# A change to a kernel

A Trainium2 kernel in Tile for eight cores. Each change is traced through the code before it is run; then its result is given, and at the end why.

## The inputs

From the reference program:

~~~python
D_MODEL = 1024
BATCH = 1
SEQ = 512
DEPTH = 2
CHUNK = 64
HEAD_DIM = 64
QBLOCK = 128
ROPE_THETA = 10000.0
EPS = 1e-6
NEG = -1e30
A_HEADS = 8
IDX_HEADS = 4
IDX_DIM = 64
IDX_TOPK_MAX = 256
B_HEADS = 8
B_PAST_CHUNKS = 8
B_REL_CLIP = 256
C_HEADS = 8
D_HEADS = 8
D_KV_HEADS = 2
D_GROUP = D_HEADS // D_KV_HEADS
D_WINDOW = 128
D_WINDOW_CHUNKS = -(-D_WINDOW // CHUNK)
D_FF = 2816
CONV_WIDTH = 3
N_EVEN = (DEPTH + 1) // 2
N_ODD = DEPTH // 2
EVEN_SPLITS = (A_HEADS * HEAD_DIM, A_HEADS * HEAD_DIM, A_HEADS * HEAD_DIM,
               IDX_HEADS * IDX_DIM, IDX_DIM, IDX_HEADS,
               B_HEADS * HEAD_DIM, B_HEADS * HEAD_DIM, B_HEADS * HEAD_DIM)
ODD_SPLITS = (C_HEADS * HEAD_DIM, C_HEADS * HEAD_DIM, C_HEADS * HEAD_DIM, C_HEADS,
              D_HEADS * HEAD_DIM, D_KV_HEADS * HEAD_DIM, D_KV_HEADS * HEAD_DIM)
EVEN_IN = sum(EVEN_SPLITS)
ODD_IN = sum(ODD_SPLITS)
EVEN_OUT = (A_HEADS + B_HEADS) * HEAD_DIM
_drawn_inputs = setup_float32
def setup_float32(seed: int = 0) -> dict:
    key = jax.random.key(0)
    ks = jax.random.split(key, 17)
    f32 = jnp.float32
    nrm = lambda k, shape, s: jax.random.normal(k, shape, f32) * s
    return {
        'x': nrm(ks[0], (BATCH, SEQ, D_MODEL), 1.0),
        'norm_mix_g': 1.0 + nrm(ks[1], (DEPTH, D_MODEL), 0.1),
        'norm_ffn_g': 1.0 + nrm(ks[2], (DEPTH, D_MODEL), 0.1),
        'norm_out_g': 1.0 + nrm(ks[3], (D_MODEL,), 0.1),
        'even_w_in': nrm(ks[4], (N_EVEN, D_MODEL, EVEN_IN), D_MODEL ** -0.5),
        'even_w_out': nrm(ks[5], (N_EVEN, EVEN_OUT, D_MODEL), EVEN_OUT ** -0.5),
        'idx_k_ln_g': 1.0 + nrm(ks[6], (N_EVEN, IDX_DIM), 0.1),
        'idx_k_ln_b': nrm(ks[7], (N_EVEN, IDX_DIM), 0.02),
        'rel_bias': nrm(ks[8], (N_EVEN, B_HEADS, 2 * B_REL_CLIP + 1), 0.5),
        'odd_w_in': nrm(ks[9], (N_ODD, D_MODEL, ODD_IN), D_MODEL ** -0.5),
        'odd_w_out': nrm(ks[10], (N_ODD, ODD_OUT, D_MODEL), ODD_OUT ** -0.5),
        'forget_b': jax.random.uniform(ks[11], (N_ODD, C_HEADS), f32, 1.0, 5.0),
        'sinks': nrm(ks[12], (N_ODD, D_HEADS), 1.0),
        'ffn_w_up': nrm(ks[13], (DEPTH, D_MODEL, 2 * D_FF), D_MODEL ** -0.5),
        'ffn_conv_w': nrm(ks[14], (DEPTH, CONV_WIDTH, 2 * D_FF), CONV_WIDTH ** -0.5),
        'ffn_conv_b': nrm(ks[15], (DEPTH, 2 * D_FF), 0.02),
        'ffn_w_down': nrm(ks[16], (DEPTH, D_FF, D_MODEL), D_FF ** -0.5),
    }
def setup_float32(seed=0):
    import zlib
    import numpy as np
    out = dict(_drawn_inputs(seed))
    spreads = {}
    factors = {'idx_k_ln_b': 4.264, 'sinks': 8.0}
    for name, (base, spread) in spreads.items():
        noise = np.random.default_rng([zlib.crc32(name.encode()), seed]).standard_normal(out[name].shape)
        drawn = base * np.exp(spread * noise) if base else spread * noise
        out[name] = jnp.asarray(drawn.astype(out[name].dtype))
    for name, factor in factors.items():
        out[name] = (out[name] * factor).astype(out[name].dtype)
    return out
def setup_inputs():
    return {k: jnp.asarray(v).astype(jnp.bfloat16) for k, v in setup_float32(0).items()}
~~~

## The kernel

This version passes the check below. Parts that the changes do not touch are left out, as marked.

~~~python
import numpy as np
import ml_dtypes
from concourse import mybir, bass
BF = mybir.dt.bfloat16
F32 = mybir.dt.float32
AF = mybir.ActivationFunctionType
ALU = mybir.AluOpType
AX = mybir.AxisListType
RG = [list(range(8))]
NEG = -1e30
EPS = 1e-6
FP = 118
STAG = 5
WAIT0 = 6
WAIT1 = 2
MASKWAIT = 1
PE_G = True
PE_U = True
def input_shard_spec():
    c = ("core_a", "core_b", "hbm")
    return {
        "norm_ffn_g": (None, c),
        "even_w_out": (None, None, c),
        "odd_w_out": (None, None, c),
        "ffn_w_down": (None, None, c),
        "forget_b": (None, c),
        "sinks": (None, c),
        "rel_bias": (None, c, None),
    }
def _tables():
    inv = 1.0 / (10000.0 ** (np.arange(0, 64, 2, dtype=np.float32) / 64))
    ang = np.arange(512, dtype=np.float32)[:, None] * inv[None, :]
    c, s = np.cos(ang), np.sin(ang)
    return np.concatenate([c, c, -s, s], axis=1).astype(np.float32)
def kernel(tc, ins, outs):
    nc = tc.nc
# ... lines 37 to 42 left out
    p = np.arange(128)
    ident_np = np.eye(128, dtype=np.float32)
    tri_np = (p[:, None] <= p[None, :]).astype(np.float32)
    causal_np = np.where(p[None, :] <= p[:, None], 0.0, NEG).astype(np.float32)
# ... lines 47 to 56 left out
    with (
        tc.sbuf_pool(name="wt", bufs=1) as wt,
        tc.sbuf_pool(name="gx", bufs=1) as gx,
        tc.sbuf_pool(name="wk", bufs=2) as wk,
        tc.sbuf_pool(name="sm", bufs=4) as sm,
        tc.psum_pool(name="psum", bufs=8) as psp,
        tc.tile_pool(name="dr", bufs=1, space=bass.MemoryType.DRAM) as dr,
    ):
        maskG = gx.tile([128, 3, 512], BF, name="maskG")
        yG = [gx.tile([128, 8, 128], BF, name=f"yG{b}") for b in range(4)]
        Gx = [[gx.tile([128, 8, 65], F32, name=f"G{b}{i}") for i in range(2)] for b in range(4)]
        aG = [gx.tile([128, 8, 3, 128], BF, name=f"aG{b}") for b in range(4)]
        allg = [maskG[:]] + [t[:] for t in yG] + [t[:] for g in Gx for t in g] + [t[0:FP] for t in aG]
        with tc.collective(replica_groups=RG, shared_outs=allg, sems=33) as cc:
            body(locals())
def body(v):
    tc, nc, ins, out, pid, cc = (v[k] for k in ("tc", "nc", "ins", "out", "pid", "cc"))
    wt, wk, sm, psp, dr = (v[k] for k in ("wt", "wk", "sm", "psp", "dr"))
    maskG, yG, Gx, aG = (v[k] for k in ("maskG", "yG", "Gx", "aG"))
    rope_d, adm_d, cbf_d, tri_d, ropeb_d = (v[k] for k in ("rope_d", "adm_d", "cbf_d", "tri_d", "ropeb_d"))
    dma = nc.sync.dma_start
    nsem = [0]
    def gather(dst, src, pattern, **sizes):
        s = cc.sems[nsem[0]]
        nsem[0] += 1
        inc = cc.remote_dma_broadcast_einops(dst, src, remote_sem=s, repeat=pattern, sizes=sizes or None)
        cc.wait_inc(s, inc, acquire=[dst])
    ixc = tc.sbuf_pool(name="ix", bufs=1)
    ix = ixc.__enter__()
    xpc = tc.sbuf_pool(name="xp", bufs=1)
    xp = xpc.__enter__()
    xt = xp.tile([128, 4, 1024], BF, name="xt")
    cbf = wt.tile([128, 896], BF, name="cbf")
    gv = wt.tile([12, 128], BF, name="gv")
# ... lines 91 to 99 left out
    rdram = dr.tile([1, 768], BF, name="rdram")
    adma(out=rdram[0:1, 0:513], in_=ins["rel_bias"][0])
    adma(out=rdram[0:1, 513:768].rearrange("o (i u) -> o i u", u=1), in_=bass.AP(ins["rel_bias"], 512, [[513, 1], [0, 255], [1, 1]]))
    wi0 = ix.tile([128, 8, 324], BF, name="wi0")
    dma(out=wi0[:], in_=ins["even_w_in"][0][:, 1536:1860].rearrange("(a p) d -> p a d", p=128))
    lnr = ix.tile([128, 2, 64], BF, name="lnr")
# ... lines 106 to 108 left out
    tC = ix.tile(B4, F32, name="tC")
    tD = ix.tile(B4, F32, name="tD")
    rope = ix.tile([128, 4, 128], F32, name="rope")
    dma(out=rope[:], in_=rope_d[:, :].rearrange("(b p) d -> p b d", p=128))
    ropeq = ix.tile([48, 128], F32, name="ropeq")
    adm = ix.tile([128, 256], BF, name="adm")
    nc.gpsimd.memset(adm[:], 0.0)
    gvo = wt.tile([4, 128], BF, name="gvo")
    dma(out=gvo[0:1, :], in_=ins["norm_mix_g"][1:2, bass.ds(pid * 128, 128)])
# ... lines 118 to 122 left out
    win = [wt.tile([128, 8, 384], BF, name="win0"), wt.tile([128, 8, 385], BF, name="win1")]
    def load_cols(dst, src, off):
        n = dst.shape[-1]
        dma(out=dst, in_=src[:, bass.ds(off, n)].rearrange("(a p) d -> p a d", p=128))
    ropeb = wt.tile([128, 4, 128], BF, name="ropeb")
    dma(out=ropeb[:], in_=ropeb_d[:, :].rearrange("(b p) d -> p b d", p=128))
    dma(out=cbf[:, 128:896], in_=cbf_d[:, 128:896])
    cv = wt.tile([16, 354], BF, name="cv")
# ... lines 131 to 136 left out
    xo = wt.tile([128, 4, 128], BF, name="xo")
    dma(out=xo[:], in_=ins["x"][0][:, bass.ds(pid * 128, 128)].rearrange("(b p) d -> p b d", p=128))
    toep = wt.tile([128, 512], BF, name="toep")
    dma(out=toep[:], in_=bass.AP(rdram[:].tensor, rdram[:].offset + 129, [[1, 128], [1, 512]]))
    wup, wdn = [None, None], [None, None]
    def load_out(name, t):
        src = ins[name][0]
        dma(out=t[0:64], in_=src[0:512, :].rearrange("(a p) d -> p a d", p=64))
        dma(out=t[64:128], in_=src[512:1024, :].rearrange("(a p) d -> p a d", p=64))
    def load_up(l, pool):
        wup[l] = pool.tile([128, 8, 2, 354], BF, name=f"wup{l}")
        nc.gpsimd.memset(wup[l][:, :, :, 352:354], 0.0)
        for g in range(2):
            dma(out=wup[l][:, :, g, 0:352], in_=ins["ffn_w_up"][l][:, bass.ds(pid * 352 + 2816 * g, 352)].rearrange("(a p) d -> p a d", p=128))
    def load_dn(l, pool):
        wdn[l] = pool.tile([128, 8, 3, 128], BF, name=f"wdn{l}")
        src = ins["ffn_w_down"][l].rearrange("(r f) d -> r f d", r=8)
        for r in range(8):
            dma(out=wdn[l][0:117, r], in_=src[r, 0:351, :].rearrange("(p m) d -> p m d", m=3))
        dma(out=wdn[l][117:118, :, 0, :], in_=src[:, 351:352, :].rearrange("r o d -> o r d"))
    wout = [wt.tile([128, 8, 128], BF, name=f"wout{l}") for l in range(2)]
# ... lines 158 to 165 left out
    fb = wt.tile([128, 1], BF, name="fb")
    dma(out=fb[:], in_=bass.AP(ins["forget_b"], 0, [[0, 128], [1, 1]]))
    sk = wt.tile([1, 1], BF, name="sk")
    dma(out=sk[:], in_=ins["sinks"][:, :])
    tri = wt.tile([128, 128], F32, name="tri")
# ... lines 171 to 174 left out
    onesb = wt.tile([128, 128], BF, name="onesb")
    nc.vector.memset(onesb[:], 1.0)
    mhalf = wt.tile([128, 4], F32, name="mhalf")
    nc.vector.memset(mhalf[:], -0.5)
    onesf = wt.tile([128, 128], F32, name="onesf")
    nc.vector.memset(onesf[:], 1.0)
    tpx = psp.tile([128, 1024], BF, name="tp", tag="ps")
    nc.tensor.transpose(tpx[:, 0:8], gv[0:8, :], cbf[0:8, 0:8])
    gcol = wt.tile([128, 8], F32, name="gcol")
    nc.vector.tensor_scalar(out=gcol[:], in0=tpx[:, 0:8], scalar1=32.0, scalar2=None, op0=ALU.mult)
    G0 = wt.tile([128, 4, 8, 128], BF, name="G0")
    ss0 = wt.tile([128, 4], F32, name="ss0")
    rs0 = wt.tile([128, 4], F32, name="rs0")
    hqa = wt.tile([128, 8, 48], BF, name="hqa")
    for b in range(4):
        tp = psp.tile([128, 1024], BF, name="tp", tag="ps")
# ... lines 191 to 199 left out
    for b in range(4):
        junk = wk.tile([128, 1024], BF, name="ob")
# ... lines 202 to 212 left out
    def rope_ops(eng, dst, x, tab, shape, name, dt):
        A = (xq if dt == F32 else wk).tile([128] + shape, dt, name=name + "A")[:x.shape[0]]
        B = (xq if dt == F32 else wk).tile([128] + shape, dt, name=name + "B")[:x.shape[0]]
        bc = lambda t, n: t.unsqueeze(1).to_broadcast([x.shape[0], shape[0], n])
        eng.tensor_tensor(out=A, in0=x, in1=bc(tab[:, 0:64], 64), op=ALU.mult)
        eng.tensor_tensor(out=B[:, :, 0:32], in0=x[:, :, 32:64], in1=bc(tab[:, 64:96], 32), op=ALU.mult)
        eng.tensor_tensor(out=B[:, :, 32:64], in0=x[:, :, 0:32], in1=bc(tab[:, 96:128], 32), op=ALU.mult)
        eng.tensor_tensor(out=dst, in0=A, in1=B, op=ALU.add)
    def emit_index():
        pki = psp.tile([128, 512], F32, name="pm", tag="ps")
# ... lines 223 to 225 left out
        pq = psp.tile([128, 512], F32, name="pm", tag="ps")
        for a in range(8):
            nc.tensor.matmul(pq[0:48, 0:324], lhsT=hqa[:, a, :], rhs=wi0[:, a, :], start=(a == 0), stop=(a == 7))
        tpc = psp.tile([128, 1024], BF, name="tp", tag="ps")
# ... lines 230 to 232 left out
        ksum = sm.tile([128, 4], F32, name="ksum")
        nc.vector.tensor_reduce(out=ksum[:], in_=pk3, axis=AX.X, op=ALU.add)
        kc = ix.tile(B4, F32, name="kc")
        nc.vector.scalar_tensor_tensor(out=kc[:], in0=ksum[:].unsqueeze(2).to_broadcast(B4), scalar=-1.0 / 64, in1=pk3, op0=ALU.mult, op1=ALU.add)
        ksq = ix.tile(B4, F32, name="ksq")
        kg = ix.tile(B4, F32, name="kg")
# ... lines 239 to 241 left out
        kB = ix.tile(B4, F32, name="kB")
        pool.tensor_tensor(out=kB[:, :, lo], in0=kg[:, :, hi], in1=rope[:, :, 64:96], op=ALU.mult)
        pool.tensor_tensor(out=kB[:, :, hi], in0=kg[:, :, lo], in1=rope[:, :, 96:128], op=ALU.mult)
        kA = ix.tile(B4, F32, name="kA")
        nc.vector.tensor_tensor(out=kA[:], in0=kg[:], in1=rope[:, :, 0:64], op=ALU.mult)
        nc.vector.tensor_scalar(out=ss0[:], in0=ss0[:], scalar1=1024 * EPS, scalar2=None, op0=ALU.add)
        ve = sm.tile([128, 4], F32, name="ve")
        kvar = sm.tile([128, 4], F32, name="kvar")
        nc.vector.tensor_reduce(out=kvar[:], in_=ksq[:], axis=AX.X, op=ALU.add)
        nc.vector.tensor_scalar(out=ve[:], in0=ss0[:], scalar1=EPS, scalar2=None, op0=ALU.mult)
        qib = xq.tile([48, 4, 64], BF, name="qib")
        rqA = xq.tile([48, 4, 64], F32, name="rqA")
        rqB = xq.tile([48, 4, 64], F32, name="rqB")
# ... lines 255 to 257 left out
        krs = sm.tile([128, 4], F32, name="krs")
# ... lines 259 to 265 left out
        wq = sm.tile([128, 4], F32, name="wq")
        pool.memset(wq[:], 0.0)
        kib = xq.tile(B4, BF, name="kib")
# ... lines 269 to 272 left out
        tpq = psp.tile([128, 1024], BF, name="tp", tag="ps")
        for i in range(4):
            nc.tensor.transpose(tpq[0:64, 48 * i:48 * i + 48], qib[:, i], cbf[0:48, 0:48])
        tpk = psp.tile([128, 1024], BF, name="tp", tag="ps")
        for b in range(4):
            nc.tensor.transpose(tpk[0:64, 128 * b:128 * b + 128], kib[:, b], ident)
        kiT = xq.tile([64, 512], BF, name="kiT")
        qiT = xq.tile([64, 4, 64], BF, name="qiT")
# ... lines 281 to 284 left out
        sc = xq.tile([128, 256], F32, name="score")
        for h in range(4):
            ps = psp.tile([128, 512], F32, name="pss", tag="ps")
            for u in range(2):
                nc.tensor.matmul(ps[64 * u:64 * u + 64, 0:256], lhsT=qiT[:, h, :], rhs=kiT[:, 256 * u:256 * u + 256], start=True, stop=True)
            rl = xq.tile([128, 256], F32, name="rl", bufs=2)
# ... lines 291 to 293 left out
    def topk(sc, kA):
        scw = xq.tile([128, 256], F32, name="scw")
        tv = xq.tile([128, 128], F32, name="tv")
        for it in range(16):
            src = sc if it == 0 else scw
            t8 = tv[:, 8 * it:8 * it + 8]
            nc.vector.max(out=t8, in_=src[:])
            yield
            if it < 15:
                nc.vector.match_replace(out=scw[:], in_to_replace=t8, in_values=src[:], imm_value=-3e38)
                yield
        hi_v = tv[64:128, :]
        rev = bass.AP(hi_v.tensor, hi_v.offset + 127, [list(hi_v.ap[0]), [-1, 128]])
        mm = xq.tile([64, 128], F32, name="mm")
        nc.vector.tensor_tensor(out=mm[:], in0=tv[0:64, :], in1=rev, op=ALU.max)
        yield
        thr = sm.tile([128, 1], F32, name="thr")
        nc.vector.tensor_reduce(out=thr[0:64], in_=mm[:], axis=AX.X, op=ALU.min)
        yield
        nc.vector.tensor_copy(out=thr[64:128], in_=thr[0:64])
        yield
        gt = kA[:].rearrange("p b d -> p (b d)")
        eq = xq.tile([128, 256], F32, name="eq")
        cg = sm.tile([128, 1], F32, name="cg")
        ce = sm.tile([128, 1], F32, name="ce")
        nc.vector.tensor_scalar(out=gt, in0=sc[:], scalar1=thr[:], scalar2=0.0, op0=ALU.is_gt, op1=ALU.add, accum_out=cg[:])
        nc.vector.tensor_scalar(out=eq[:], in0=sc[:], scalar1=thr[:], scalar2=0.0, op0=ALU.is_equal, op1=ALU.add, accum_out=ce[:])
        off = sm.tile([128, 1], F32, name="off")
        nc.vector.tensor_tensor(out=off[0:64], in0=cg[0:64], in1=cg[64:128], op=ALU.add)
        nc.vector.tensor_scalar(out=gt, in0=gt, scalar1=-NEG, scalar2=NEG, op0=ALU.mult, op1=ALU.add)
        nc.vector.tensor_tensor(out=off[64:128], in0=off[0:64], in1=ce[0:64], op=ALU.add)
        yield
        nc.vector.tensor_tensor_scan(out=scw[:], data0=eq[:], data1=eq[:], initial=off[:], op0=ALU.add, op1=ALU.bypass)
        yield
        nc.vector.scalar_tensor_tensor(out=eq[:], in0=scw[:], scalar=128.0, in1=eq[:], op0=ALU.is_le, op1=ALU.mult)
        yield
        mk = wt.tile([128, 256], BF, name="mk")
        nc.vector.scalar_tensor_tensor(out=mk[:], in0=eq[:], scalar=-NEG, in1=gt, op0=ALU.mult, op1=ALU.add)
        s_ = cc.sems[nsem[0]]
        nsem[0] += 1
        inc = 0
        for h in range(2):
            inc += cc.remote_dma_broadcast_einops(maskG[:, :, 256 * h:256 * h + 256], mk[64 * h:64 * h + 48, :], remote_sem=s_, repeat="R (b j) k -> S (R j) b k", sizes=dict(b=3))
        cc.wait_inc(s_, inc, acquire=[maskG[:]])
    def emit_hres():
        tpx = psp.tile([128, 1024], BF, name="tp", tag="ps")
        for b in range(4):
            nc.tensor.transpose(tpx[:, 128 * b:128 * b + 128], xo[:, b, :], ident)
        nc.tensor.transpose(tpx[:, 512:515], gvo[0:3, :], cbf[0:3, 0:3])
        nc.scalar.copy(out=hres[:], in_=tpx[:, 0:512])
        nc.scalar.activation(out=gown[:], in_=tpx[:, 512:515], func=AF.Copy, scale=32.0)
    hres = wt.tile([128, 512], F32, name="hres")
    gown = wt.tile([128, 3], F32, name="gown")
    cvT = wt.tile([128, 3, 16], F32, name="cvT")
    GS = [g for g, on in ((0, PE_G), (1, PE_U)) if on]
    diag = [wt.tile([128, max(len(GS), 1), 3, 4, FP], BF, name=f"diag{l}") for l in range(2)]
    def build_diag(l, eng):
        for gi, g in enumerate(GS):
            for m in range(3):
                for t in range(4):
                    r = (l * 3 + t) * 2 + g if t < 3 else 12 + 2 * l + g
                    eng.tensor_scalar(out=diag[l][0:FP, gi, m, t, :], in0=ident[0:FP, 0:FP], scalar1=cvT[0:FP, m, r:r + 1], scalar2=1.0, op0=ALU.mult, op1=ALU.mult)
                    yield
    qT = [wt.tile([128, 512], BF, name=f"qT{l}") for l in range(2)]
    kT = [wt.tile([128, 512], BF, name=f"kT{l}") for l in range(2)]
    qkv = [wt.tile([128, 4, 384], BF, name=f"qkv{l}") for l in range(2)]
    hs = [wt.tile([128, 6, 514], BF, name=f"hs{l}") for l in range(2)]
    for l in range(2):
        nc.gpsimd.memset(hs[l][:, :, 0:2], 0.0)
    nlf = wt.tile([128, 4], F32, name="nlf")
    nlfs = wt.tile([128, 4], F32, name="nlfs")
    negF = wt.tile([33, 512], BF, name="negF")
    nc.gpsimd.memset(negF[:], 0.0)
    def mm_in(l, b, G):
        ps = psp.tile([128, 512], F32, name="pm", tag="ps")
        N = 384 + l
        for a in range(8):
            nc.tensor.matmul(ps[:, 0:N], lhsT=G[:, a, 0:128], rhs=win[l][:, a, 0:N], start=(a == 0), stop=(a == 7))
        return ps
    def in_proj(l, b, G, rs):
        ps = mm_in(l, b, G)
        yield
        yield from pace(5)
        if l == 1:
            z = sm.tile([128, 1], F32, name="z")
            nc.vector.scalar_tensor_tensor(out=z[:], in0=ps[:, 384:385], scalar=rs, in1=fb[:], op0=ALU.mult, op1=ALU.add)
        nc.scalar.activation(out=qkv[l][:, b, :], in_=ps[:, 0:384], func=AF.Copy, scale=rs)
        yield
        if l == 1:
            mz = sm.tile([128, 1], F32, name="mz")
            nc.vector.tensor_scalar(out=mz[:], in0=z[:], scalar1=0.0, scalar2=None, op0=ALU.min)
            az = sm.tile([128, 1], F32, name="az")
            nc.scalar.activation(out=az[:], in_=z[:], func=AF.Abs)
            u = sm.tile([128, 1], F32, name="u")
            nc.scalar.activation(out=u[:], in_=az[:], func=AF.Exp, scale=-1.0)
            ln = sm.tile([128, 1], F32, name="ln")
            nc.scalar.activation(out=ln[:], in_=u[:], func=AF.Ln, bias=1.0)
        x = qkv[l][:, b, 0:256].rearrange("p (s h d) -> p s h d", s=2, h=2)[:, :, l, :]
        rope_ops(nc.vector if l else nc.gpsimd, x, x, ropeb[:, b, :], [2, 64], "rp", BF)
        yield
        if l == 0:
            yield from pace(2)
        tp = psp.tile([128, 1024], BF, name="tp", tag="ps")
        nc.tensor.transpose(tp[:, 0:128], qkv[l][:, b, 0:128], ident)
        nc.tensor.transpose(tp[:, 128:256], qkv[l][:, b, 128:256], ident)
        yield
        if l == 0:
            nc.scalar.activation(out=qT[l][:, 128 * b:128 * b + 128], in_=tp[:, 0:128], func=AF.Copy, scale=0.125)
        else:
            nc.vector.tensor_scalar(out=qT[l][:, 128 * b:128 * b + 128], in0=tp[:, 0:128], scalar1=0.125, scalar2=None, op0=ALU.mult)
        nc.scalar.copy(out=kT[l][:, 128 * b:128 * b + 128], in_=tp[:, 128:256])
        if l == 1:
            nc.vector.tensor_tensor(out=nlf[:, b:b + 1], in0=ln[:], in1=mz[:], op=ALU.subtract)
            yield
            pf = psp.tile([128, 512], F32, name="pa", tag="ps")
            if b:
                nc.tensor.matmul(pf[0:1, 0:128], lhsT=nlfs[:, b - 1:b], rhs=onesf[:], start=True, stop=False)
            nc.tensor.matmul(pf[0:1, 0:128], lhsT=nlf[:, b:b + 1], rhs=tri[:], start=(b == 0), stop=True)
            if b == 0:
                nc.vector.tensor_copy(out=nlfs[:, 0:1], in_=nlf[:, 0:1])
            else:
                nc.vector.tensor_tensor(out=nlfs[:, b:b + 1], in0=nlfs[:, b - 1:b], in1=nlf[:, b:b + 1], op=ALU.add)
            yield
            cols = slice(128 * b, 128 * b + 128)
            nc.vector.tensor_copy(out=negF[0:1, cols], in_=pf[0:1, 0:128])
            nc.vector.tensor_tensor(out=negF[32:33, cols], in0=pf[0:1, 0:128], in1=negF[0:1, cols], op=ALU.subtract)
        yield
    def scores(l, b, hd):
        s = psp.tile([128, 512], F32, name="pss", tag="ps")
        p0 = 64 * hd
        n = 128 * (b + 1)
        nx, k0 = n, 0
        qs = qT[l][p0:p0 + 64, 128 * b:128 * b + 128]
        if l == 0 and hd == 0:
            msk = chunkm if b == 0 else maskG[:, b - 1, 0:n]
            nc.tensor.matmul(s[:, 0:n], lhsT=qs, rhs=kT[l][p0:p0 + 64, 0:n], start=True, stop=False)
            nc.tensor.matmul(s[:, 0:n], lhsT=ident, rhs=msk, start=False, stop=True)
        elif l == 0:
            nc.tensor.matmul(s[:, 0:n], lhsT=qs, rhs=kT[l][p0:p0 + 64, 0:n], start=True, stop=False)
            for c in range(b + 1):
                d = b - c
                nc.tensor.matmul(s[:, 128 * c:128 * c + 128], lhsT=toep[:, 128 * d:128 * d + 128], rhs=anti, start=False, stop=(c == b))
        elif hd == 0:
            nc.tensor.matmul(s[:, 0:n], lhsT=qs, rhs=kT[l][p0:p0 + 64, 0:n], start=True, stop=False)
            nc.tensor.matmul(s[:, n - 128:n], lhsT=ident, rhs=causal, start=False, stop=False)
            nc.tensor.matmul(s[:, 0:n], lhsT=onesb[0:33, :], rhs=negF[:, 0:n], start=False, stop=True)
        else:
            k0 = max(b - 1, 0)
            n = 128 * (b + 1 - k0)
            nx = n + 1
            nc.tensor.matmul(s[:, 0:n], lhsT=ident, rhs=winm[:, 256 - n:256], start=True, stop=False)
            nc.tensor.matmul(s[:, 0:n], lhsT=qs, rhs=kT[l][p0:p0 + 64, 128 * k0:128 * k0 + n], start=False, stop=False)
            nc.tensor.matmul(s[:, n:n + 1], lhsT=onesb[0:1, :], rhs=sk[:], start=False, stop=True)
        return s, n, nx, k0
    def attend(l, b, heads, y, act_scale=False):
        sc = []
        for hd in heads:
            sc.append(scores(l, b, hd))
            yield
        Ps = []
        rsum = sm.tile([128, 2], F32, name="rsum", bufs=8)
        for i, (s, n, nx, k0) in enumerate(sc):
            mx = sm.tile([128, 1], F32, name="mx")
            nc.vector.tensor_reduce(out=mx[:], in_=s[:, 0:nx], axis=AX.X, op=ALU.max, negate=True)
            P = wk.tile([128, 520], BF, name="P", bufs=3)
            nc.scalar.activation(out=P[:, 0:nx], in_=s[:, 0:nx], func=AF.Exp, bias=mx[:], accum_out=rsum[:, i:i + 1])
            Ps.append(P)
            yield
        yield
        tp = psp.tile([128, 1024], BF, name="tp", tag="ps")
        PT = wk.tile([128, 1024], BF, name="PT", bufs=3)
        c0 = 0
        for i, (s, n, nx, k0) in enumerate(sc):
            for k in range(n // 128):
                nc.tensor.transpose(tp[:, c0 + 128 * k:c0 + 128 * k + 128], Ps[i][:, 128 * k:128 * k + 128], ident)
            c0 += n
        yield
        nc.scalar.copy(out=PT[:, 0:c0], in_=tp[:, 0:c0])
        ri = sm.tile([128, 2], F32, name="ri")
        nc.vector.reciprocal(out=ri[:, 0:len(heads)], in_=rsum[:, 0:len(heads)])
        yield
        o = psp.tile([128, 512], F32, name="pa", tag="ps")
        c0 = 0
        for i, (s, n, nx, k0) in enumerate(sc):
            hd, nb = heads[i], n // 128
            for k in range(nb):
                nc.tensor.matmul(o[:, 64 * i:64 * i + 64], lhsT=PT[:, c0 + 128 * k:c0 + 128 * k + 128], rhs=qkv[l][:, k0 + k, 256 + 64 * hd:320 + 64 * hd], start=(k == 0), stop=(k == nb - 1))
            c0 += n
        yield
        for i, hd in enumerate(heads):
            if act_scale:
                nc.scalar.activation(out=y[:, 64 * hd:64 * hd + 64], in_=o[:, 64 * i:64 * i + 64], func=AF.Copy, scale=ri[:, i:i + 1])
            else:
                nc.vector.tensor_scalar(out=y[:, 64 * hd:64 * hd + 64], in0=o[:, 64 * i:64 * i + 64], scalar1=ri[:, i:i + 1], scalar2=None, op0=ALU.mult)
        yield
    def send_y(b, y):
        tp = psp.tile([128, 1024], BF, name="tp", tag="ps")
        nc.tensor.transpose(tp[:, 0:128], y[:], ident)
        yield
        ym = wk.tile([128, 128], BF, name="ym")
        nc.scalar.copy(out=ym[:], in_=tp[:, 0:128])
        gather(yG[b][:], ym[:], "R p f -> S p R f")
        for _ in range(WAIT[0]):
            yield
    def send_h(b, gc, G):
        msg = wk.tile([128, 65], F32, name="msg")
        h = hres[:, 128 * b:128 * b + 128]
        sq = wk.tile([128, 128], BF, name="sq")
        nc.scalar.activation(out=sq[:], in_=h, func=AF.Square)
        nc.vector.tensor_scalar(out=msg[:, 0:64].bitcast(BF), in0=h, scalar1=gc, scalar2=None, op0=ALU.mult)
        yield
        ps = psp.tile([128, 512], F32, name="pa", tag="ps")
        nc.tensor.matmul(ps[:, 0:1], lhsT=sq[:], rhs=onesb[:, 0:1], start=True, stop=True)
        yield
        nc.vector.tensor_scalar(out=msg[:, 64:65], in0=ps[:, 0:1], scalar1=128 * EPS, scalar2=None, op0=ALU.add)
        gather(G[:], msg[:], "R p f -> S p R f")
        for _ in range(WAIT[0]):
            yield
    def out_proj(l, b):
        o = psp.tile([128, 512], F32, name="pa", tag="ps")
        for a in range(8):
            nc.tensor.matmul(o[:, 0:128], lhsT=wout[l][:, a, :], rhs=yG[b][:, a, :], start=(a == 0), stop=(a == 7))
        yield
        hb = hres[:, 128 * b:128 * b + 128]
        nc.vector.tensor_tensor(out=hb, in0=o[:, 0:128], in1=hb, op=ALU.add)
    def rstd(G):
        ss = sm.tile([128, 1], F32, name="ss")
        nc.vector.tensor_reduce(out=ss[:], in_=G[:, :, 64:65].rearrange("p a b -> p (a b)"), axis=AX.X, op=ALU.add)
        r = sm.tile([128, 1], F32, name="rstd", bufs=8)
        nc.gpsimd.tensor_tensor(out=r[:], in0=ss[:], in1=mhalf[:, 0:1], op=ALU.pow)
        return r[:]
    def ffn(l, b, Gf):
        G = Gf[:].bitcast(BF)
        c0 = 2 + 128 * b
        def up(g):
            ps = psp.tile([128, 512], F32, name="pm", tag="ps")
            for m in range(3):
                for a in range(8):
                    nc.tensor.matmul(ps[0:FP, 128 * m:128 * m + 128], lhsT=wup[l][:, a, g, m:354:3], rhs=G[:, a, 0:128], start=(a == 0), stop=(a == 7))
            return ps
        def evac(g, ps):
            nc.vector.tensor_tensor(out=hs[l][0:FP, 3 * g:3 * g + 3, c0:c0 + 128], in0=ps[0:FP, 0:384].rearrange("p (w f) -> p w f", w=3),
                                    in1=rb[0:FP].unsqueeze(1).to_broadcast([FP, 3, 128]), op=ALU.mult)
        def conv(g):
            cp = psp.tile([128, 512], F32, name="pm", tag="ps")
            for m in range(3):
                ccv = cp[0:FP, 128 * m:128 * m + 128]
                for t in (3, 0, 1, 2):
                    src = onesb[0:FP, :] if t == 3 else hs[l][0:FP, 3 * g + m, 128 * b + t:128 * b + t + 128]
                    nc.tensor.matmul(ccv, lhsT=diag[l][0:FP, GS.index(g), m, t, :], rhs=src, start=(t == 3), stop=(t == 2))
            return cp
        while lock[0] not in (None, b):
            yield
        lock[0] = b
        def tap(g, m, t):
            r = (l * 3 + t) * 2 + g
            return hs[l][0:FP, 3 * g + m, 128 * b + t:128 * b + t + 128], cvT[0:FP, m, r:r + 1]
        def conv_vec(g):
            cp = wk.tile([128, 384], F32, name=f"cp{g}")
            for m in range(3):
                src, w = tap(g, m, 2)
                nc.scalar.activation(out=cp[0:FP, 128 * m:128 * m + 128], in_=src, func=AF.Identity, scale=w, bias=cvT[0:FP, m, 12 + 2 * l + g:13 + 2 * l + g])
            yield
            for m in range(3):
                for t in (1, 0):
                    src, w = tap(g, m, t)
                    cs = cp[0:FP, 128 * m:128 * m + 128]
                    nc.vector.scalar_tensor_tensor(out=cs, in0=src, scalar=w, in1=cs, op0=ALU.mult, op1=ALU.add)
            return cp
        rs = rstd(Gf)
        p0 = up(0)
        yield
        dgr = wk.tile([128, 128], BF, name="dgr")
        nc.vector.tensor_scalar(out=dgr[:], in0=ident, scalar1=rs, scalar2=None, op0=ALU.mult)
        rp = psp.tile([128, 512], F32, name="pa", tag="ps")
        nc.tensor.matmul(rp[:, 0:128], lhsT=onesb[:], rhs=dgr[:], start=True, stop=True)
        p1 = up(1)
        rb = wk.tile([128, 128], F32, name="rb")
# ... lines 572 to 574 left out
        if PE_G:
            evac(1, p1)
            cg = conv(0)
        else:
            cg = yield from conv_vec(0)
            evac(1, p1)
        yield
        th = wk.tile([128, 384], BF, name="th")
        nc.scalar.activation(out=th[0:FP], in_=cg[0:FP, 0:384], func=AF.Tanh, scale=0.5)
        if PE_U:
            cu = conv(1)
        else:
            cu = yield from conv_vec(1)
        yield
        a1 = wk.tile([128, 384], BF, name="a1")
        nc.vector.scalar_tensor_tensor(out=a1[0:FP], in0=th[0:FP], scalar=1.0, in1=cg[0:FP, 0:384], op0=ALU.add, op1=ALU.mult)
        yield
        act = wk.tile([128, 3, 128], BF, name="act")
        nc.vector.tensor_tensor(out=act[0:FP].rearrange("p m f -> p (m f)"), in0=a1[0:FP], in1=cu[0:FP, 0:384], op=ALU.mult)
        lock[0] = None
        gather(aG[b][0:FP], act[0:FP], "R p m f -> S p R m f")
        for _ in range(WAIT[0] + 1):
            yield
    KT = [(r, m, FP if m == 0 else FP - 1) for r in range(8) for m in range(3)]
    def down(l, b):
        o = psp.tile([128, 512], F32, name="pa", tag="ps")
        for i, (r, m, K) in enumerate(KT):
            nc.tensor.matmul(o[:, 0:128], lhsT=wdn[l][0:K, r, m, :], rhs=aG[b][0:K, r, m, :], start=(i == 0), stop=(i == 23))
        yield
        hb = hres[:, 128 * b:128 * b + 128]
        nc.vector.scalar_tensor_tensor(out=hb, in0=o[:, 0:128], scalar=0.5, in1=hb, op0=ALU.mult, op1=ALU.add)
    def final(b, hbf):
        o = psp.tile([128, 512], F32, name="pa", tag="ps")
        nc.tensor.matmul(o[:, 0:128], lhsT=hbf, rhs=ident2, start=True, stop=False)
        for i, (r, m, K) in enumerate(KT):
            nc.tensor.matmul(o[:, 0:128], lhsT=aG[b][0:K, r, m, :], rhs=wdn[1][0:K, r, m, :], start=False, stop=(i == 23))
        yield
        msg = wk.tile([128, 65], F32, name="msg")
        junk = wk.tile([128, 128], BF, name="sq")
        s1 = sm.tile([128, 1], F32, name="s1")
        nc.scalar.activation(out=junk[:], in_=o[:, 0:128], func=AF.Square, scale=0.5, accum_out=s1[:])
        nc.vector.tensor_scalar(out=msg[:, 0:64].bitcast(BF), in0=o[:, 0:128], scalar1=0.5, scalar2=None, op0=ALU.mult)
        yield
        nc.vector.tensor_scalar(out=msg[:, 64:65], in0=s1[:], scalar1=128 * EPS, scalar2=None, op0=ALU.add)
        G = Gx[b][1]
        gather(G[:], msg[:], "R p f -> S p R f")
        for _ in range(WAIT[0]):
            yield
        r = rstd(G)
        yield
        ob = wk.tile([128, 1024], BF, name="ob")
        nc.vector.scalar_tensor_tensor(out=ob[:].rearrange("p (a f) -> p a f", a=8), in0=G[:].bitcast(BF)[:, :, 0:128], scalar=r, in1=gout[:].rearrange("p (a f) -> p a f", a=8), op0=ALU.mult, op1=ALU.mult)
        dma(out=out[0][128 * b:128 * b + 128, :], in_=ob[:])
    lock = [None]
    WAIT = [WAIT0]
    early = [True]
    def pace(n):
        for _ in range(n):
            if not early[0]:
                return
            yield
    hbf = wt.tile([128, 4, 128], BF, name="hbf")
    ys = {}
    def pre(b):
        yield from in_proj(0, b, G0[:, b], rs0[:, b:b + 1])
        ys[b] = wk.tile([128, 128], BF, name="y", bufs=4)
        yield from attend(0, b, (1,), ys[b], True)
    def main(b):
        yield from attend(0, b, (0,), ys[b], b == 0)
        yield from send_y(b, ys[b])
        yield from out_proj(0, b)
        yield from send_h(b, gown[:, 1:2], Gx[b][0])
        yield from ffn(0, b, Gx[b][0])
        yield from down(0, b)
        yield from send_h(b, gown[:, 0:1], Gx[b][1])
        r = rstd(Gx[b][1])
        yield from in_proj(1, b, Gx[b][1][:].bitcast(BF), r)
        y = wk.tile([128, 128], BF, name="y", bufs=4)
        yield from attend(1, b, (1, 0), y)
        yield from send_y(b, y)
        yield from out_proj(1, b)
        nc.scalar.copy(out=hbf[:, b, :], in_=hres[:, 128 * b:128 * b + 128])
        yield from send_h(b, gown[:, 2:3], Gx[b][0])
        yield from ffn(1, b, Gx[b][0])
        yield from final(b, hbf[:, b, :])
    def chain(*gs):
        for g in gs:
            yield from g
    def delay(n):
        for _ in range(n):
            yield
    live = []
    def rounds(n=None, until=None):
        k = 0
        while live and (n is None or k < n):
            for g in list(live):
                try:
                    next(g)
                except StopIteration:
                    live.remove(g)
                    if g is until:
                        return
            k += 1
    E = mybir.EngineType
    with tc.manual_schedule(engines={E.PE, E.DVE, E.Activation, E.Pool}):
        sc, kA = emit_index()
        for _ in build_diag(0, nc.gpsimd):
            pass
        emit_hres()
        nc.gpsimd.memset(toep[0:64, 0:64], NEG)
        tk = topk(sc, kA)
        live += [tk, chain(pre(0), main(0)), chain(delay(5), pre(1)), chain(delay(9), pre(2)), chain(delay(13), pre(3)),
                 chain(delay(20), build_diag(1, nc.gpsimd))]
        rounds(until=tk)
        WAIT[0] = WAIT1
        early[0] = False
        xqc.__exit__(None, None, None)
        ixc.__exit__(None, None, None)
        latec = tc.sbuf_pool(name="late", bufs=1)
        late = latec.__enter__()
        gout = late.tile([128, 1024], BF, name="gout")
        dma(out=gout[:], in_=bass.AP(ins["norm_out_g"], 0, [[0, 128], [1, 1024]]))
        nc.vector.tensor_scalar(out=gout[:], in0=gout[:], scalar1=32.0, scalar2=None, op0=ALU.mult)
        rounds(MASKWAIT)
        for b in range(1, 4):
            live.append(main(b))
            rounds(STAG if b < 3 else None)
        latec.__exit__(None, None, None)
~~~

## The check

Each version is built for the chip and then run in the instruction-level simulator with its race detector on. The run must end, and the outputs must be finite and agree with the reference within bounds. A version can fail by a data race, a semaphore race, a deadlock, NaN or inf, wrong values, a read of memory that it has not written, or a refusal by the build. The simulator fills memory that was never written with NaN and refuses most reads of bytes that still belong to an earlier tile. Tile gives a tile its slot at its first write; tiles of one tag take their slots in the order in which the code first writes them, while other ready work may be reordered; a deadlock over slots is found when the kernel is built.

## Change 1, to the kernel above

~~~diff
--- before.py
+++ after.py
@@ -10,10 +10,8 @@
 NEG = -1e30
 EPS = 1e-6
 FP = 118
-STAG = 5
-WAIT0 = 6
-WAIT1 = 2
-MASKWAIT = 1
+MSG_LAT = 2.2
+ACT_LAT = 4.0
 PE_G = True
 PE_U = True
 def input_shard_spec():
@@ -69,11 +67,83 @@
         allg = [maskG[:]] + [t[:] for t in yG] + [t[:] for g in Gx for t in g] + [t[0:FP] for t in aG]
         with tc.collective(replica_groups=RG, shared_outs=allg, sems=33) as cc:
             body(locals())
+class Engine:
+    def __init__(self, real, key, log):
+        self._real, self._key, self._log = real, key, log
+    def __getattr__(self, name):
+        call = getattr(self._real, name)
+        if not callable(call) or name == "dma_start":
+            return call
+        def wrapped(*args, **kw):
+            out = kw.get("out", args[0] if args else None)
+            cols = 1
+            src = kw.get("in_", kw.get("in0"))
+            for ap in (out, src):
+                c = 1
+                for d in getattr(ap, "shape", (1,))[1:]:
+                    c *= int(d)
+                cols = max(cols, c)
+            if self._key == "PE":
+                w = kw.get("lhsT", args[2] if len(args) > 2 else None)
+                c = 1
+                for d in out.shape[1:]:
+                    c *= int(d)
+                cost = 0.00055 * max(c, 48) * (4 if getattr(w, "dtype", BF) == F32 else 1)
+            elif self._key == "ACT":
+                cost = 0.1 + 0.00078 * cols + 0.09 * ("accum_out" in kw)
+                if kw.get("func") == AF.Ln:
+                    cost += 2.6
+            elif self._key == "DVE":
+                cost = 0.062 + 0.00104 * cols
+            else:
+                cost = 0.5 if kw.get("op") == ALU.pow else 0.12 + 0.002 * cols
+            self._log.append((self._key, cost))
+            return call(*args, **kw)
+        return wrapped
+class Core:
+    def __init__(self, nc, log):
+        self._nc = nc
+        self.tensor = Engine(nc.tensor, "PE", log)
+        self.scalar = Engine(nc.scalar, "ACT", log)
+        self.vector = Engine(nc.vector, "DVE", log)
+        self.gpsimd = Engine(nc.gpsimd, "POOL", log)
+    def __getattr__(self, name):
+        return getattr(self._nc, name)
+class Plan:
+    HOP = {"PE": 0.2, "ACT": 0.18, "DVE": 0.13, "POOL": 0.15}
+    def __init__(self, log):
+        self.log, self.free, self.live = log, dict.fromkeys(self.HOP, 0.0), []
+    def add(self, gen, ready=0.0):
+        self.live.append([ready, len(self.live), gen])
+    def run(self, until=None):
+        while self.live:
+            item = min(self.live, key=lambda x: (x[0], x[1]))
+            del self.log[:]
+            try:
+                extra = next(item[2]) or 0.0
+                done = False
+            except StopIteration:
+                extra, done = 0.0, True
+            t, last = item[0], None
+            for key, cost in self.log:
+                if last not in (None, key):
+                    t += self.HOP[last]
+                t = max(t, self.free[key]) + cost
+                self.free[key], last = t, key
+            if last is not None:
+                t += self.HOP[last]
+            item[0] = t + extra
+            if done:
+                self.live = [x for x in self.live if x is not item]
+                if item[2] is until:
+                    return t
 def body(v):
     tc, nc, ins, out, pid, cc = (v[k] for k in ("tc", "nc", "ins", "out", "pid", "cc"))
     wt, wk, sm, psp, dr = (v[k] for k in ("wt", "wk", "sm", "psp", "dr"))
     maskG, yG, Gx, aG = (v[k] for k in ("maskG", "yG", "Gx", "aG"))
     rope_d, adm_d, cbf_d, tri_d, ropeb_d = (v[k] for k in ("rope_d", "adm_d", "cbf_d", "tri_d", "ropeb_d"))
+    log = []
+    nc = Core(nc, log)
     dma = nc.sync.dma_start
     nsem = [0]
     def gather(dst, src, pattern, **sizes):
@@ -357,9 +427,8 @@
     qT = [wt.tile([128, 512], BF, name=f"qT{l}") for l in range(2)]
     kT = [wt.tile([128, 512], BF, name=f"kT{l}") for l in range(2)]
     qkv = [wt.tile([128, 4, 384], BF, name=f"qkv{l}") for l in range(2)]
-    hs = [wt.tile([128, 6, 514], BF, name=f"hs{l}") for l in range(2)]
-    for l in range(2):
-        nc.gpsimd.memset(hs[l][:, :, 0:2], 0.0)
+    hs = {}
+    gone = set()
     nlf = wt.tile([128, 4], F32, name="nlf")
     nlfs = wt.tile([128, 4], F32, name="nlfs")
     negF = wt.tile([33, 512], BF, name="negF")
@@ -371,9 +440,10 @@
             nc.tensor.matmul(ps[:, 0:N], lhsT=G[:, a, 0:128], rhs=win[l][:, a, 0:N], start=(a == 0), stop=(a == 7))
         return ps
     def in_proj(l, b, G, rs):
+        while b and ("in", l, b - 1) not in gone:
+            yield 0.3
         ps = mm_in(l, b, G)
         yield
-        yield from pace(5)
         if l == 1:
             z = sm.tile([128, 1], F32, name="z")
             nc.vector.scalar_tensor_tensor(out=z[:], in0=ps[:, 384:385], scalar=rs, in1=fb[:], op0=ALU.mult, op1=ALU.add)
@@ -391,8 +461,6 @@
         x = qkv[l][:, b, 0:256].rearrange("p (s h d) -> p s h d", s=2, h=2)[:, :, l, :]
         rope_ops(nc.vector if l else nc.gpsimd, x, x, ropeb[:, b, :], [2, 64], "rp", BF)
         yield
-        if l == 0:
-            yield from pace(2)
         tp = psp.tile([128, 1024], BF, name="tp", tag="ps")
         nc.tensor.transpose(tp[:, 0:128], qkv[l][:, b, 0:128], ident)
         nc.tensor.transpose(tp[:, 128:256], qkv[l][:, b, 128:256], ident)
@@ -418,6 +486,7 @@
             nc.vector.tensor_copy(out=negF[0:1, cols], in_=pf[0:1, 0:128])
             nc.vector.tensor_tensor(out=negF[32:33, cols], in0=pf[0:1, 0:128], in1=negF[0:1, cols], op=ALU.subtract)
         yield
+        gone.add(("in", l, b))
     def scores(l, b, hd):
         s = psp.tile([128, 512], F32, name="pss", tag="ps")
         p0 = 64 * hd
@@ -455,7 +524,7 @@
         for i, (s, n, nx, k0) in enumerate(sc):
             mx = sm.tile([128, 1], F32, name="mx")
             nc.vector.tensor_reduce(out=mx[:], in_=s[:, 0:nx], axis=AX.X, op=ALU.max, negate=True)
-            P = wk.tile([128, 520], BF, name="P", bufs=3)
+            P = wk.tile([128, 520], BF, name="P", bufs=5)
             nc.scalar.activation(out=P[:, 0:nx], in_=s[:, 0:nx], func=AF.Exp, bias=mx[:], accum_out=rsum[:, i:i + 1])
             Ps.append(P)
             yield
@@ -490,15 +559,14 @@
         tp = psp.tile([128, 1024], BF, name="tp", tag="ps")
         nc.tensor.transpose(tp[:, 0:128], y[:], ident)
         yield
-        ym = wk.tile([128, 128], BF, name="ym")
+        ym = wk.tile([128, 128], BF, name="ym", bufs=4)
         nc.scalar.copy(out=ym[:], in_=tp[:, 0:128])
         gather(yG[b][:], ym[:], "R p f -> S p R f")
-        for _ in range(WAIT[0]):
-            yield
+        yield MSG_LAT
     def send_h(b, gc, G):
-        msg = wk.tile([128, 65], F32, name="msg")
+        msg = wk.tile([128, 65], F32, name="msg", bufs=4)
         h = hres[:, 128 * b:128 * b + 128]
-        sq = wk.tile([128, 128], BF, name="sq")
+        sq = wk.tile([128, 128], BF, name="sq", bufs=4)
         nc.scalar.activation(out=sq[:], in_=h, func=AF.Square)
         nc.vector.tensor_scalar(out=msg[:, 0:64].bitcast(BF), in0=h, scalar1=gc, scalar2=None, op0=ALU.mult)
         yield
@@ -507,8 +575,7 @@
         yield
         nc.vector.tensor_scalar(out=msg[:, 64:65], in0=ps[:, 0:1], scalar1=128 * EPS, scalar2=None, op0=ALU.add)
         gather(G[:], msg[:], "R p f -> S p R f")
-        for _ in range(WAIT[0]):
-            yield
+        yield MSG_LAT
     def out_proj(l, b):
         o = psp.tile([128, 512], F32, name="pa", tag="ps")
         for a in range(8):
@@ -524,7 +591,6 @@
         return r[:]
     def ffn(l, b, Gf):
         G = Gf[:].bitcast(BF)
-        c0 = 2 + 128 * b
         def up(g):
             ps = psp.tile([128, 512], F32, name="pm", tag="ps")
             for m in range(3):
@@ -532,22 +598,27 @@
                     nc.tensor.matmul(ps[0:FP, 128 * m:128 * m + 128], lhsT=wup[l][:, a, g, m:354:3], rhs=G[:, a, 0:128], start=(a == 0), stop=(a == 7))
             return ps
         def evac(g, ps):
-            nc.vector.tensor_tensor(out=hs[l][0:FP, 3 * g:3 * g + 3, c0:c0 + 128], in0=ps[0:FP, 0:384].rearrange("p (w f) -> p w f", w=3),
+            nc.vector.tensor_tensor(out=hs[l, b][0:FP, 3 * g:3 * g + 3, 2:130], in0=ps[0:FP, 0:384].rearrange("p (w f) -> p w f", w=3),
                                     in1=rb[0:FP].unsqueeze(1).to_broadcast([FP, 3, 128]), op=ALU.mult)
         def conv(g):
             cp = psp.tile([128, 512], F32, name="pm", tag="ps")
             for m in range(3):
                 ccv = cp[0:FP, 128 * m:128 * m + 128]
                 for t in (3, 0, 1, 2):
-                    src = onesb[0:FP, :] if t == 3 else hs[l][0:FP, 3 * g + m, 128 * b + t:128 * b + t + 128]
+                    src = onesb[0:FP, :] if t == 3 else hs[l, b][0:FP, 3 * g + m, t:t + 128]
                     nc.tensor.matmul(ccv, lhsT=diag[l][0:FP, GS.index(g), m, t, :], rhs=src, start=(t == 3), stop=(t == 2))
             return cp
-        while lock[0] not in (None, b):
-            yield
+        while lock[0] not in (None, b) or (b and ("ffn", l, b - 1) not in gone):
+            yield 0.3
         lock[0] = b
+        hs[l, b] = wk.tile([128, 6, 130], BF, name=f"hs{l}")
+        if b:
+            nc.gpsimd.tensor_copy(out=hs[l, b][0:FP, :, 0:2], in_=hs[l, b - 1][0:FP, :, 128:130])
+        else:
+            nc.gpsimd.memset(hs[l, b][:, :, 0:2], 0.0)
         def tap(g, m, t):
             r = (l * 3 + t) * 2 + g
-            return hs[l][0:FP, 3 * g + m, 128 * b + t:128 * b + t + 128], cvT[0:FP, m, r:r + 1]
+            return hs[l, b][0:FP, 3 * g + m, t:t + 128], cvT[0:FP, m, r:r + 1]
         def conv_vec(g):
             cp = wk.tile([128, 384], F32, name=f"cp{g}")
             for m in range(3):
@@ -592,9 +663,9 @@
         act = wk.tile([128, 3, 128], BF, name="act")
         nc.vector.tensor_tensor(out=act[0:FP].rearrange("p m f -> p (m f)"), in0=a1[0:FP], in1=cu[0:FP, 0:384], op=ALU.mult)
         lock[0] = None
+        gone.add(("ffn", l, b))
         gather(aG[b][0:FP], act[0:FP], "R p m f -> S p R m f")
-        for _ in range(WAIT[0] + 1):
-            yield
+        yield ACT_LAT
     KT = [(r, m, FP if m == 0 else FP - 1) for r in range(8) for m in range(3)]
     def down(l, b):
         o = psp.tile([128, 512], F32, name="pa", tag="ps")
@@ -609,8 +680,8 @@
         for i, (r, m, K) in enumerate(KT):
             nc.tensor.matmul(o[:, 0:128], lhsT=aG[b][0:K, r, m, :], rhs=wdn[1][0:K, r, m, :], start=False, stop=(i == 23))
         yield
-        msg = wk.tile([128, 65], F32, name="msg")
-        junk = wk.tile([128, 128], BF, name="sq")
+        msg = wk.tile([128, 65], F32, name="msg", bufs=4)
+        junk = wk.tile([128, 128], BF, name="sq", bufs=4)
         s1 = sm.tile([128, 1], F32, name="s1")
         nc.scalar.activation(out=junk[:], in_=o[:, 0:128], func=AF.Square, scale=0.5, accum_out=s1[:])
         nc.vector.tensor_scalar(out=msg[:, 0:64].bitcast(BF), in0=o[:, 0:128], scalar1=0.5, scalar2=None, op0=ALU.mult)
@@ -618,21 +689,13 @@
         nc.vector.tensor_scalar(out=msg[:, 64:65], in0=s1[:], scalar1=128 * EPS, scalar2=None, op0=ALU.add)
         G = Gx[b][1]
         gather(G[:], msg[:], "R p f -> S p R f")
-        for _ in range(WAIT[0]):
-            yield
+        yield MSG_LAT
         r = rstd(G)
         yield
         ob = wk.tile([128, 1024], BF, name="ob")
         nc.vector.scalar_tensor_tensor(out=ob[:].rearrange("p (a f) -> p a f", a=8), in0=G[:].bitcast(BF)[:, :, 0:128], scalar=r, in1=gout[:].rearrange("p (a f) -> p a f", a=8), op0=ALU.mult, op1=ALU.mult)
         dma(out=out[0][128 * b:128 * b + 128, :], in_=ob[:])
     lock = [None]
-    WAIT = [WAIT0]
-    early = [True]
-    def pace(n):
-        for _ in range(n):
-            if not early[0]:
-                return
-            yield
     hbf = wt.tile([128, 4, 128], BF, name="hbf")
     ys = {}
     def pre(b):
@@ -660,21 +723,6 @@
     def chain(*gs):
         for g in gs:
             yield from g
-    def delay(n):
-        for _ in range(n):
-            yield
-    live = []
-    def rounds(n=None, until=None):
-        k = 0
-        while live and (n is None or k < n):
-            for g in list(live):
-                try:
-                    next(g)
-                except StopIteration:
-                    live.remove(g)
-                    if g is until:
-                        return
-            k += 1
     E = mybir.EngineType
     with tc.manual_schedule(engines={E.PE, E.DVE, E.Activation, E.Pool}):
         sc, kA = emit_index()
@@ -683,20 +731,21 @@
         emit_hres()
         nc.gpsimd.memset(toep[0:64, 0:64], NEG)
         tk = topk(sc, kA)
-        live += [tk, chain(pre(0), main(0)), chain(delay(5), pre(1)), chain(delay(9), pre(2)), chain(delay(13), pre(3)),
-                 chain(delay(20), build_diag(1, nc.gpsimd))]
-        rounds(until=tk)
-        WAIT[0] = WAIT1
-        early[0] = False
+        plan = Plan(log)
+        plan.add(tk)
+        plan.add(chain(pre(0), main(0)), 0.3)
+        for b in range(1, 4):
+            plan.add(pre(b), 0.3 + 0.5 * b)
+        plan.add(build_diag(1, nc.gpsimd), 8.0)
+        t = plan.run(until=tk)
         xqc.__exit__(None, None, None)
         ixc.__exit__(None, None, None)
         latec = tc.sbuf_pool(name="late", bufs=1)
         late = latec.__enter__()
         gout = late.tile([128, 1024], BF, name="gout")
         dma(out=gout[:], in_=bass.AP(ins["norm_out_g"], 0, [[0, 128], [1, 1024]]))
-        nc.vector.tensor_scalar(out=gout[:], in0=gout[:], scalar1=32.0, scalar2=None, op0=ALU.mult)
-        rounds(MASKWAIT)
+        nc.gpsimd.tensor_scalar(out=gout[:], in0=gout[:], scalar1=32.0, scalar2=1.0, op0=ALU.mult, op1=ALU.mult)
         for b in range(1, 4):
-            live.append(main(b))
-            rounds(STAG if b < 3 else None)
+            plan.add(main(b), t + MSG_LAT + 0.01 * b)
+        plan.run()
         latec.__exit__(None, None, None)
~~~

### Trace

1. The diff, in order.
   - Pacing constants give way to `MSG_LAT` and `ACT_LAT`.
   - `Engine`, `Core` and `Plan` are added. `nc` becomes a logging wrapper, and the next generator emitted is the one with the smallest modelled time.
   - `hs` changes from two [128,6,514] tiles in `wt` to tiles [128,6,130] in `wk`, keyed (l, b).
   - `gone` gates `in_proj` and `ffn`; the `pace` calls go.
   - `P` gets 5 slots; `ym`, `msg` and `sq` get 4.
   - The waits after `gather` become one timed yield.
   - The `gout` scaling moves to gpsimd.
   - Mains 1 to 3 join together at `t + MSG_LAT + 0.01 * b`.

2. Does the wrapper alter any instruction? `wrapped` ends in `return call(*args, **kw)` on the real engine. `dma_start` is returned unwrapped, and `nc.sync` passes through `Core.__getattr__`. A positional transpose gives `args[0]` as output and `args[2]` as the identity. `match_replace` has neither `in_` nor `in0`, so its cost uses `out`. `del self.log[:]` empties the list that the engines share. The instructions are unchanged; only their order differs.

3. Semaphores: `sems=33`. The mask takes one. Each block gathers `yG` twice, three `send_h`, `aG` twice and one `final`, which makes 8; 4 × 8 + 1 = 33. Each gather takes its own index, and no wait is removed, because the deleted yields were Python pacing. Every core runs the same modelled order, so indices match across cores. `Gx[b][0]` is overwritten remotely only after the layer-1 `yG` exchange, which follows each peer's own layer-0 reads through the `aG` message.

4. `hs` columns. Block 0: gpsimd memset of 0:2. Block b: `in_=hs[l, b - 1][0:FP, :, 128:130]`. `evac` writes 2:130; `conv` reads `t:t + 128`, so t=0 reads 0:128 and t=2 reads 2:130. The old indices 128b+t in a row of 514 hold the same values. Who orders block b after b-1? `("ffn", l, b - 1) not in gone` holds it, and `gone.add` follows both evacuations. The copy is bf16 SBUF to SBUF, legal for gpsimd. Partitions 118 to 127 are never read. The `evac(0, p0)` call is in left-out lines.

5. Slots of `hs{l}`: two. `hs[0,2]` needs the slot of `hs[0,0]`, whose last readers (its convolutions and the copy into `hs[0,1]`) are emitted before `hs[0,1]` is marked gone. `hs[0,3]` follows the same way after block 1. The slots turn over.

6. Space. The old `hs` took 2·6·514·2 = 12336 bytes; the new takes 2·2·1560 = 6240. `P` adds 2080, `ym` 512, `msg` 520, `sq` 512. The net is a reduction.

7. Can `in_proj(1,b)` read `nlfs[:, b-1]` unwritten, or attention read an earlier block's `kT`? The gate waits for `gone.add(("in", l, b))`, after all those writes are emitted. The RAW edges are then tracked by Tile.

8. Can a main run before its `pre`? `main(b)` has no gate and evaluates `ys[b]` at once. Modelled times: one `in_proj(0,b)` costs 1.89 (PE) + 0.58 (ACT) + 1.40 (Pool) + 0.34 (PE) + 0.58 (ACT), about 4.8. Starting at 0.3, 5.3, 10.6 and 15.9, with Pool contention from `build_diag(1)`, `in_proj(0,3)` ends near 21.
   `topk` costs 31 × 0.458 = 14.2 plus a tail of 3.5, near 17.7 alone. That would put `main(3)` near 19.9, before `ys[3]` exists.

9. Step 8 omits DVE contention. `run` books a whole step when it is popped, so `nc.scalar.copy(out=PT...)` followed by `reciprocal` books DVE past idle time. Popped at 7.26 for block 0, it ends near 8.03, and `topk` loses about 0.6. Block 1's costs about 0.7, the reductions another 0.5 or so, and main 0's out-projection and `send_h` steps more around 18.5. `topk` then ends near 20 to 21, and `main(3)` starts near 22.5 to 23. `ys[3]` exists about 1.5 earlier. The second head's half of `y` is also emitted first, because `pre(3)` is ahead in the same step sequence. The margin is real but thin.

10. `diag[1]`: 24 steps of about 0.5 from 8.0 end near 22; `ffn(1,0)` comes after a second exchange chain, well past 35. `gout` is bound when `topk` ends, and `final(0)` is later still. For `gout`, gpsimd works SBUF to SBUF in bf16 in the two-op form that `build_diag` also emits. It waits for a DMA into bytes freed by `ix`, whose accesses were all emitted before; no later Pool instruction is needed by that DMA.

11. PSUM, 8 slots under tag `ps`. A tile that stays open in emission order while eight others are open could deadlock. When mains 1 to 3 join, `ffn(0,0)` holds at most `p0`, `p1`, `rp`; `lock` admits one FFN. `pre(3)` and mains 1 to 3 hold one each, since `s` is consumed before `tp`. The total is 7. In layer 1, a two-head attention holds two `s`, but the FFN gate spaces blocks by several units, so three such attentions together with a full FFN are not reached.

12. `wk` tags. `P`: at most 4 in that window, 5 slots. `msg`: live over two yields, one per block, 4 slots. `y`: one per block, 4 slots; layer 1's `y(1,0)` follows the release of `ys[0]`. `PT` stays at 3, live from the copy to the next step's matmuls. Mains 1 to 3 in lockstep can hold three; `pre(3)` would be a fourth if it bunched with `main(3)`. It runs about 1.5 ahead, and the reductions of 256, 384 and 512 columns spread the three further, so its matmuls are emitted before `main(3)` copies. `rstd` has 8 slots for at most one per block.

13. Weighing. Data order, semaphores, space and operand rules close. The riskiest new access is the halo read `hs[l, b - 1][0:FP, :, 128:130]`, closed by `("ffn", l, b - 1) not in gone`. What remains is modelled timing: `ys[3]` at the start of `main(3)` (a failed build) and a fourth live `PT` (a possible slot deadlock). Both come out safe on the arithmetic, with modest margin. The forecast is a pass.

Verdict before the run: it passes the check (chance of passing: 70 in 100).

### Result

The version passed the check.

## Why change 1 passed

A near version deadlocked:

~~~text
concourse.bass_interp.DeadlockException: Deadlock detected!
Tile msg_1027 (needed by I-1030, InstTensorScalarPtr from kernel.py::101) is waiting for a slot of tag 'msg' (without tag= or offset=, a tile's tag is its name) of pool 'wk' (bufs=2); all of that tag's slots are held by msg_1015, msg_1020.
If the tiles on a line above must be live at the same time, raise bufs= for their tag or give some of them another tag.
Core 0, ins I-1031, InstTensorScalarPtr from kernel.py::101 deadlocked waiting for instruction I-1030, InstTensorScalarPtr from kernel.py::101 to start in instruction I-1031
[cut]
~~~

From that version to this one (the hunks that bear on the fault; 6 others are left out):

~~~diff
--- before.py
+++ after.py
@@ -442,4 +441,6 @@
         return ps
     def in_proj(l, b, G, rs):
+        while b and ("in", l, b - 1) not in gone:
+            yield 0.3
         ps = mm_in(l, b, G)
         yield
@@ -558,12 +560,12 @@
         nc.tensor.transpose(tp[:, 0:128], y[:], ident)
         yield
-        ym = wk.tile([128, 128], BF, name="ym")
+        ym = wk.tile([128, 128], BF, name="ym", bufs=4)
         nc.scalar.copy(out=ym[:], in_=tp[:, 0:128])
         gather(yG[b][:], ym[:], "R p f -> S p R f")
         yield MSG_LAT
     def send_h(b, gc, G):
-        msg = wk.tile([128, 65], F32, name="msg")
+        msg = wk.tile([128, 65], F32, name="msg", bufs=4)
         h = hres[:, 128 * b:128 * b + 128]
-        sq = wk.tile([128, 128], BF, name="sq")
+        sq = wk.tile([128, 128], BF, name="sq", bufs=4)
         nc.scalar.activation(out=sq[:], in_=h, func=AF.Square)
         nc.vector.tensor_scalar(out=msg[:, 0:64].bitcast(BF), in0=h, scalar1=gc, scalar2=None, op0=ALU.mult)
@@ -658,4 +664,5 @@
         nc.vector.tensor_tensor(out=act[0:FP].rearrange("p m f -> p (m f)"), in0=a1[0:FP], in1=cu[0:FP, 0:384], op=ALU.mult)
         lock[0] = None
+        gone.add(("ffn", l, b))
         gather(aG[b][0:FP], act[0:FP], "R p m f -> S p R m f")
         yield ACT_LAT
@@ -674,6 +681,6 @@
             nc.tensor.matmul(o[:, 0:128], lhsT=aG[b][0:K, r, m, :], rhs=wdn[1][0:K, r, m, :], start=False, stop=(i == 23))
         yield
-        msg = wk.tile([128, 65], F32, name="msg")
-        junk = wk.tile([128, 128], BF, name="sq")
+        msg = wk.tile([128, 65], F32, name="msg", bufs=4)
+        junk = wk.tile([128, 128], BF, name="sq", bufs=4)
         s1 = sm.tile([128, 1], F32, name="s1")
         nc.scalar.activation(out=junk[:], in_=o[:, 0:128], func=AF.Square, scale=0.5, accum_out=s1[:])
~~~

The easiest place to break was a `wk` tag with too few slots for the new order. Tiles of one tag take slots in the order in which the code first writes them, and under `tc.manual_schedule` each listed engine keeps its emitted order. In `send_h`, `msg` is written in one step and finished two yields later by `msg[:, 64:65]` and the gather. With time-driven emission, several blocks can open a `msg` before any closes one.

The near version had two slots. Its message says so: msg_1027 waits for a slot, and `all of that tag's slots are held by msg_1015, msg_1020`. Likely those two still needed DVE writes queued behind the write of msg_1027, which could not start.

This version writes `msg = wk.tile([128, 65], F32, name="msg", bufs=4)` in `send_h` and in `final`. Only four blocks exist, and each finishes one `msg` before it opens another, so four slots cover every interleaving. `sq` and `ym` get the same count.

The gates on `("ffn", l, b - 1)` and `("in", l, b - 1)` also space the blocks, and keep the halo and `nlfs` reads after their writers. The message blames only the slots; which change alone would suffice was not run.

On a chip. No chip run of this version is shown, and a pass in the simulator leaves that open.

The trace in hindsight. The forecast was right. Step 12 decided it: `msg` "live over two yields, one per block, 4 slots".

Four steps gave weak grounds. Steps 8, 9 and 12 rested on guessed model times for `ys[3]` and a fourth `PT`; the pass settles both for this emission order, though not the guessed margins. Step 11 likewise estimated the PSUM interleaving.

Step 8's "near 19.9" is only its case without DVE contention: 17.7 + 2.2 + 0.03 is 19.93, and `run` pops the smallest ready time, so the step holds on that premise; step 9 then adds the contention. No run prints either time.

Step 4 noted that the `evac(0, p0)` call is left out; the pass settles that doubt.

To carry over. When emission order in a manually scheduled Tile kernel becomes dynamic, count for each tag how many tiles can be open at once, first written but with their last use not yet emitted, and compare that with `bufs`.
